# A change to a kernel

A Trainium2 kernel in raw Bass. Each change is traced through the code before it is run; then its result is given, and at the end why.

## The inputs

From the reference program:

~~~python
D_MODEL = 1024
BATCH = 1
SEQ = 512
DEPTH = 1
DEC_BATCH = 1
DEC_SEQ = 512
PAST_LEN = 128
D_MIX = D_MODEL
ATT_HEADS = 8
Q_LORA = 256
KV_LORA = 128
NOPE_DIM = 64
ROPE_DIM = 32
V_DIM = 64
QK_DIM = NOPE_DIM + ROPE_DIM
ATT_WIDTH = ATT_HEADS * V_DIM
HG_HEADS = 4
HG_KEY = 128
HG_VAL = 128
HG_KW = HG_HEADS * HG_KEY
HG_WIDTH = HG_HEADS * HG_VAL
D_FF = 4 * D_MODEL
PLE_DIM = 256
Q_BLOCK = 128
CHUNK = 64
ROPE_THETA = 10000.0
EPS = 1e-6
IN_SIZES = (Q_LORA, KV_LORA, ROPE_DIM, HG_KW, HG_KW, HG_KW, HG_WIDTH, HG_WIDTH)
IN_COLS = sum(IN_SIZES)
IN_SPLITS = tuple(int(s) for s in np.cumsum(IN_SIZES)[:-1])
kernel_name = 'hymba_mla_hgrn2_bidir_encoder'
_drawn_inputs = setup_inputs
def setup_inputs(seed: int = 0) -> dict:
    key = jax.random.key(seed)
    ks = jax.random.split(key, 22)
    f32 = jnp.float32
    def nrm(k, shape, scale):
        return jax.random.normal(k, shape, f32) * scale
    def gain(k, shape):
        return 1.0 + 0.01 * jax.random.normal(k, shape, f32)
    return {
        'x_prompt': nrm(ks[0], (BATCH, SEQ, D_MODEL), 1.0),
        'x_sample': nrm(ks[1], (DEC_BATCH, DEC_SEQ, D_MODEL), 1.0),
        'p_prompt': nrm(ks[2], (DEPTH, BATCH, SEQ, PLE_DIM), 1.0),
        'p_sample': nrm(ks[3], (DEPTH, DEC_BATCH, DEC_SEQ, PLE_DIM), 1.0),
        'norm_mix_pre': gain(ks[4], (DEPTH, D_MODEL)),
        'w_in': nrm(ks[5], (DEPTH, D_MODEL, IN_COLS), D_MODEL ** -0.5),
        'q_norm': gain(ks[6], (DEPTH, Q_LORA)),
        'w_uq': nrm(ks[7], (DEPTH, Q_LORA, ATT_HEADS * QK_DIM), Q_LORA ** -0.5),
        'kv_norm': gain(ks[8], (DEPTH, KV_LORA)),
        'w_ukv': nrm(ks[9], (DEPTH, KV_LORA, ATT_HEADS * (NOPE_DIM + V_DIM)), KV_LORA ** -0.5),
        'att_out_norm': gain(ks[10], (DEPTH, ATT_WIDTH)),
        'hg_lb': nrm(ks[11], (2, DEPTH, HG_KW), 0.5),
        'hg_out_norm': gain(ks[12], (DEPTH, HG_WIDTH)),
        'w_o': nrm(ks[13], (DEPTH, D_MIX, D_MODEL), D_MIX ** -0.5),
        'norm_mix_post': gain(ks[14], (DEPTH, D_MODEL)),
        'norm_mlp_pre': gain(ks[15], (DEPTH, D_MODEL)),
        'w_up': nrm(ks[16], (DEPTH, D_MODEL, D_FF), D_MODEL ** -0.5),
        'w_down': nrm(ks[17], (DEPTH, D_FF, D_MODEL), D_FF ** -0.5),
        'norm_mlp_post': gain(ks[18], (DEPTH, D_MODEL)),
        'w_ple': nrm(ks[19], (DEPTH, PLE_DIM, D_MODEL), PLE_DIM ** -0.5),
        'w_ple_gate': nrm(ks[20], (DEPTH, D_MODEL, D_MODEL), D_MODEL ** -0.5),
        'norm_ple': gain(ks[21], (DEPTH, D_MODEL)),
    }
def setup_inputs(seed=0):
    import zlib
    import numpy as np
    out = dict(_drawn_inputs(seed))
    spreads = {}
    factors = {'norm_mix_pre': 5.705,
     'q_norm': 22.994,
     'kv_norm': 18.524,
     'att_out_norm': 200.0,
     'hg_out_norm': 40.702,
     'norm_mix_post': 38.855,
     'norm_mlp_pre': 139.894,
     'norm_mlp_post': 189.742,
     'norm_ple': 200.0}
    for name, (base, spread) in spreads.items():
        noise = np.random.default_rng([zlib.crc32(name.encode()), seed]).standard_normal(out[name].shape)
        drawn = base * np.exp(spread * noise) if base else spread * noise
        out[name] = __import__('jax').numpy.asarray(drawn.astype(out[name].dtype))
    for name, factor in factors.items():
        out[name] = (out[name] * factor).astype(out[name].dtype)
    return out
~~~

## The kernel

This version passes the check below. Parts that the changes do not touch are left out, as marked.

~~~python
from contextlib import ExitStack
import numpy as np
import concourse.bass as bass
from concourse import mybir
F32 = mybir.dt.float32
F32R = mybir.dt.float32r
I32 = mybir.dt.int32
U8 = mybir.dt.uint8
ALU = mybir.AluOpType
ACT = mybir.ActivationFunctionType
AX = mybir.AxisListType
P = 128
BANK = 512
BANKS = 8
SEQ = 512
T = 1024
# ... lines 17 to 20 left out
Q_LORA, KV_LORA, ROPE, NOPE, VD = 256, 128, 32, 64, 64
QK = NOPE + ROPE
AH = 8
HH = 4
HK = 128
LATENT = Q_LORA + KV_LORA + ROPE
# ... lines 27 to 37 left out
def trunk_kernel(nc, x, p, norm_mix_pre, w_in, w_uq, w_ukv, att_out_norm, hg_lb, hg_out_norm,
                 w_o, norm_mix_post, norm_mlp_pre, w_up, w_down, norm_mlp_post, w_ple, w_ple_gate, norm_ple,
                 rope_cos, rope_sin, latent_gain, y):
    with ExitStack() as top:
# ... lines 42 to 57 left out
        recur = sb(top, "recur", [P, TT, HH, HK])
# ... lines 59 to 62 left out
        k_rope = sb(top, "k_rope", [ROPE, T])
# ... lines 64 to 85 left out
        placed, job_dve, job_act, gains_in = (sem(top, n) for n in ("placed", "job_dve", "job_act", "gains_in"))
        JOBS_DVE, JOBS_ACT = 4 + 16 + 4, 16 + 4
        def front_of():
# ... lines 89 to 91 left out
            for j in range(HH):
# ... lines 93 to 96 left out
            for j in range(HH):
# ... lines 98 to 120 left out
            slots += [("kt", 0), ("kt", 1), ("kv", 0), ("kv", 1), ("o", 0), ("o", 1)]
            after = {("kt", 0): 1, ("kv", 1): 1}
            after.update({slot: 2 for slot in slots if slot[0] == "lv" and slot[2] == 1})
            more = {("kv", 0): 1, ("kt", 1): 1, ("o", 0): 1, ("o", 1): 1}
            first_chunk = chunks.index((fill[0][0], 0))
            placed_x, taken = {}, first_chunk
            for j in range(HH):
# ... lines 128 to 132 left out
            def columns(unit):
# ... lines 134 to 136 left out
                if kind == "rope":
                    return 3 * P, ROPE
                if kind in ("q", "f", "b"):
                    return LATENT + "qfb".index(kind) * HH * P + j * P, P
                return LATENT + 3 * HH * P + (kind == "hg") * BANK, BANK
# ... lines 142 to 159 left out
            lb_raw, lb_exp, lb_inv, lb_soft, lb, lb_rest = (
                at(n, [P, 2 * HH], F32, small_at + 128 + 32 * i)
# ... lines 162 to 180 left out
            SUM_BANK, SPREAD_BANKS, HALVES = 6, [6, 7], [slice(0, BANK), slice(BANK, 2 * BANK)]
# ... lines 182 to 184 left out
            cos = at("cos", [P, SEQ], F32, scratch_at + 28672)
            sin = at("sin", [P, SEQ], F32, scratch_at + 30720)
# ... lines 187 to 196 left out
            rot = at("rot", [P, T], F32, scratch_at + 36864)
# ... lines 198 to 201 left out
            def halves(buf, g, l, query, chunk=0, chunks=CHUNKS, forward_first=False):
                size = 1 << l
                first, step = (SEQ, size - SEQ) if query else (0, SEQ + size)
                if forward_first:
                    first, step = (size, SEQ - size)
                return bass.AP(buf[:, :, :, :].tensor, g * 2 * SEQ + first + chunk * P,
                               [[part, P], [2 * size, chunks * P // (2 * size)], [step, 2], [1, size]])
            def factors(g, l, query):
# ... lines 210 to 213 left out
                first, step = (0, dirs + 1) if query else (1, dirs - 1)
                return bass.AP(tensor, base + first, [[width, P], [2, SEQ >> (l + 1)], [step, 2], [0, 1 << l]])
            loaded = [sem(top, f"x_w_loaded{i}") for i in range(RAW)]
            (w_high_made, w_low_made, done, gain_loaded, consts, levelled, squared,
             mean_made, rstd_made, xn_made, transposed, high_made, split, lb_loaded, lb_step, sig_made, lat_made,
# ... lines 219 to 225 left out
            (lgain_loaded, latent_squared, sums_full, l_mean_made, l_rstd_made, normed, p4_loaded, rope_step, q_roped, k_roped,
             job_full, q_sq_added, diag_made, spread_full) = (sem(top, "p4_" + n) for n in (
                 "lgain_loaded", "squared", "sums_full", "mean", "rstd", "normed", "loaded", "rope_step", "q_roped",
                 "k_roped", "full", "q_sq_added", "diag", "spread"))
            (k_made, k_sum_made, total_made, q_made, level_full, level_read, q_decayed, kt_full, kt_made,
             kv_full, state_made, o_full, o_read, k_picked) = (sem(top, "hg_" + n) for n in (
                 "k_made", "k_sum_made", "total_made", "q_made", "level_full", "level_read", "q_decayed",
                 "kt_full", "kt_made", "kv_full", "state_made", "o_full", "o_read", "k_picked"))
# ... lines 234 to 243 left out
            def bank_read(pe, unit, i):
# ... lines 245 to 253 left out
                else:
                    pe.wait_ge(lat_made, 2 * (j + 3 * (kind == "rope")) + i + 1)
            q_scale = float(QK) ** -0.5
            jobs = [("q_rope", 0, 0), ("q", 0, 0), ("q", 0, 1), ("q_rope", 0, 1), ("q", 1, 0), ("q", 1, 1),
                    ("q_rope", 1, 0), ("q", 2, 0), ("q", 2, 1), ("q_rope", 1, 1), ("q", 3, 0), ("q", 3, 1)]
            jobs += [("k", m, h) for m in range(4) for h in range(2)]
            jobs += [("v", i, 0) for i in range(TT)]
            JOB_BANKS = [6, 7, 2, 3, 0, 1, 4, 5]
            swap = [(r + ROPE // 2) % ROPE for r in range(ROPE)]
            def readers(n):
                kinds = [k for k, _, _ in jobs[:n + 1]]
                tiles = kinds.count("v")
                both = kinds.count("q") + kinds.count("k")
                return kinds.count("q_rope") + both + (tiles + 1) // 2, both + tiles // 2
            def sp_front(sp):
                def load(n):
                    if n >= XTILES:
                        return
                    if n >= RAW:
                        sp.wait_ge(w_low_made, n - RAW + 1)
                    unit, _ = tiles_x[n]
                    width = columns(unit)[1]
                    raw = w_raw[:, n % RAW, :]
                    if unit[0] not in wide:
                        raw = raw.rearrange("p (k c) -> p k c", k=4)[:, :, 0:width]
                    sp.dma_start(raw, weight_x(n)).then_inc(loaded[n % RAW], 16)
                for t in range(TT):
                    sp.dma_start(x_tile[:, t, :], x[t * P:(t + 1) * P, :]).then_inc(x_loaded[t], 16)
                    if t == 0:
                        sp.dma_start(gain[:, :], row(norm_mix_pre)).then_inc(gain_loaded, 16)
                    if t == 2:
                        sp.dma_start(lb_raw[:, :], hg_lb).then_inc(lb_loaded, 16)
                        sp.dma_start(lgain[:, :], latent_gain).then_inc(lgain_loaded, 16)
                    if t in (3, 4, 5, 6):
                        load(t - 3)
                for n in range(RAW, XTILES):
                    load(n)
                last = HH - 1
                uq = w_uq.rearrange("(k p) (h c) -> p k h c", p=P, h=AH)
                ukv = w_ukv.rearrange("p (h two c) -> p h two c", h=AH, two=2)
                sp.wait_ge(level_full, (last + 1) * 2 * L1)
                for k in range(2):
                    sp.dma_start(wq[:, k, AH * NOPE:].rearrange("p (h c) -> p h c", h=AH),
                                 uq[:, k, :, NOPE:QK]).then_inc(p4_loaded, 16)
                    sp.dma_start(wq[:, k, 0:AH * NOPE].rearrange("p (h c) -> p h c", h=AH),
                                 uq[:, k, :, 0:NOPE]).then_inc(p4_loaded, 16)
                sp.wait_ge(state_made, 12 * HH)
# ... lines 301 to 306 stand in the diff
                for m in range(2):
                    sp.wait_ge(q_roped, 2 * (m + 1))
                    for h in range(4):
                        sp.dma_start(q_t[NOPE:QK, 4 * m + h, :],
                                     q_rope[h * ROPE:(h + 1) * ROPE, m, :]).then_inc(placed, 16)
                sp.wait_ge(hg_made, 4 * 2)
                sp.dma_start(gain[:, 0:HH * HK], row(hg_out_norm)).then_inc(gains_in, 16)
                sp.dma_start(gain[:, HH * HK:], row(att_out_norm)).then_inc(gains_in, 16)
                sp.wait_ge(w_low_made, XTILES)
                sp.wait_ge(k_roped, 1)
                sp.dma_start(k_t4[NOPE:QK, :, :], k_rope[:, :].unsqueeze(1).broadcast_to([ROPE, AH, T])).then_inc(placed, 16)
            def pool_front(pool):
                def low(n):
                    if n >= XTILES:
                        return
                    unit, _ = tiles_x[n]
                    pool.wait_ge(w_high_made, n + 1)
                    if unit[0] == "rope":
                        raw, high, out = (t.rearrange("p (k c) -> p k c", k=4)[:, :, 0:ROPE] for t in (
                            w_raw[:, n % RAW, :], wx_high[n % XPAIRS][:, :], wx_low[n % XPAIRS][:, :]))
                    else:
                        raw, high, out = w_raw[:, n % RAW, :], wx_high[n % XPAIRS][:, :], wx_low[n % XPAIRS][:, :]
                    pool.tensor_tensor(out, raw, high.bitcast(F32), ALU.subtract).then_inc(w_low_made, 1)
                def root(t):
                    pool.wait_ge(mean_made, t + 1)
                    pool.tensor_tensor(rstd[:, t:t + 1], mean[:, t:t + 1], minus_half[:, 0:1],
                                       ALU.pow).then_inc(rstd_made, 1)
                def keys_of(j, g):
                    f = z[:, 1:3, g * SEQ:(g + 1) * SEQ]
                    pool.wait_ge(z_made, 6 * j + 5 + g)
                    if j:
                        pool.wait_ge(kt_full, 4 * (j - 1) + 2 * g + 2)
                    pool.tensor_tensor(kk[:, g, :, :], ones[:, 0:1].unsqueeze(1).broadcast_to([P, 2, SEQ]),
                                       f, ALU.subtract).then_inc(k_made, 1)
                    pool.wait_ge(k_made, j * 2 + g + 1)
                    pool.tensor_tensor(k_sum[:, g, :], kk[:, g, 0, :], kk[:, g, 1, :],
                                       ALU.add).then_inc(k_sum_made, 1)
                def totals_of(j, g):
                    if j:
                        pool.wait_ge(state_made, 12 * (j - 1) + 6 * g + 6)
                    for l in range(1, L1):
                        n = SEQ >> l
# ... lines 349 to 377 left out
                pool.wait_ge(consts, 2)
                root(0)
                root(1)
                root(2)
                root(3)
                low(0)
                root(4)
                low(1)
                for t in range(5, TT):
                    root(t)
                for unit, k in chunks[:first_chunk]:
                    if unit[0] in wide or k % 2 == 0:
                        low(tile_at[unit, k if unit[0] in wide else k // 2] + XAHEAD)
                    if unit == ("v", 1) and k in (1, 3):
                        keys_of(0, k // 2)
                    if unit == ("v", 1) and k in (5, 7):
                        totals_of(0, (k - 5) // 2)
                for j in range(HH):
                    for slot in slots:
                        if slot[0] == "lv" and slot[2] == 1:
                            decay_keys(j, slot[1])
                        if j < HH - 1:
                            if slot[0] == "kt":
                                keys_of(j + 1, slot[1])
                            if slot[0] == "o":
                                totals_of(j + 1, slot[1])
                        for unit, k in placed_x[j, slot]:
                            if unit[0] in wide or k % 2 == 0:
                                low(tile_at[unit, k if unit[0] in wide else k // 2] + XAHEAD)
                        if (j, slot) == (3, ("lv", 0, 1)):
                            pool.wait_ge(latent_squared, 2)
                            pool.tensor_tensor(latent_sq[:, 0, :], latent_sq[:, 0, :], latent_sq[:, 1, :],
                                               ALU.add).then_inc(q_sq_added, 1)
                        if (j, slot) == (3, ("lv", 2, 1)):
                            pool.wait_ge(l_mean_made, 2)
                            pool.tensor_tensor(l_rstd[:, :], l_mean[:, :], minus_half[:, 0:2 * TT],
                                               ALU.pow).then_inc(l_rstd_made, 1)
                for k in range(2):
                    latent_weight_low("wq", wq, wq_high, wq_low, k)
                for k in range(2):
                    latent_weight_low("wkv", wkv, wkv_high, wkv_low, k)
                steps_of = 0
                for kind, m, h in jobs:
# ... lines 421 to 427 stand in the diff
                def high(n):
                    if n >= XTILES:
                        return
                    unit, _ = tiles_x[n]
                    act.wait_ge(loaded[n % RAW], 16 * (n // RAW + 1))
                    if n >= XPAIRS:
                        act.wait_ge(done, ended["tile", n - XPAIRS])
                    raw, out = w_raw[:, n % RAW, :], wx_high[n % XPAIRS][:, :]
                    if unit[0] == "rope":
                        raw, out = (t.rearrange("p (k c) -> p k c", k=4)[:, :, 0:ROPE] for t in (raw, out))
                    act.activation(out, raw, ACT.Copy).then_inc(w_high_made, 1)
                def square(t):
                    act.wait_ge(x_loaded[t], 16)
                    if t:
                        act.wait_ge(squared, t)
                    act.activation(junk[:, :], x_tile[:, t, :], ACT.Square,
                                   accum_out=ssq[:, t:t + 1]).then_inc(squared, 1)
                def turned(t):
                    for b in range(2):
                        act.wait_ge(transposed, 2 * t + b + 1)
                        act.activation(h_high[:, 4 * b:4 * b + 4, t * P:(t + 1) * P],
                                       ps[:, 4 + 2 * (t % 2) + b, :].rearrange("p (k t) -> p k t", k=4),
                                       ACT.Copy).then_inc(high_made, 1)
                def evict(unit):
                    kind, j = unit
                    for i, bank in enumerate(banks_x[unit]):
                        if kind == "v" and i % 2:
                            continue
                        act.wait_ge(done, ended["bank", unit, i])
                        if kind == "v":
                            act.activation(hg_vg[:, 0, 4 * j + i, :], ps[:, bank, :], ACT.Copy).then_inc(v_act, 1)
                        elif kind in ("lat", "rope"):
                            half = slice(i * BANK, (i + 1) * BANK)
                            out = latent[:, j, half] if kind == "lat" else k_rope[:, half]
                            act.activation(out, ps[0:out.shape[0], bank, :], ACT.Copy).then_inc(lat_made, 1)
                        else:
                            n = sig_index(unit, i)
                            if n >= 2:
                                sig_taken(act, n - 2)
                            else:
                                act.wait_ge(xn_made, TT)
                            act.activation(sig[:, n % 2, :], ps[:, bank, :], ACT.Sigmoid).then_inc(sig_made, 1)
                def pick_keys(j, l, g):
# ... lines 471 to 478 left out
                def latent_square(m):
                    act.wait_ge(lat_made, 2 * m + 2)
# ... lines 481 to 483 left out
                def latent_high(n):
                    m, h = LAT_PARTS[n]
                    act.wait_ge(normed, n + 1)
                    act.activation(lat_high[m][:, HALVES[h]], latent[:, m, HALVES[h]], ACT.Copy).then_inc(w_high_made, 1)
# ... lines 488 to 517 left out
                for j in range(HH):
                    for slot in slots:
# ... lines 520 to 525 left out
                        elif slot[0] == "kt":
# ... lines 527 to 531 left out
                        elif slot[0] == "o":
                            g = slot[1]
                            act.wait_ge(o_full, 2 * j + g + 1)
                            act.activation(recur[:, CHUNKS * g:CHUNKS * (g + 1), j, :],
                                           ps[:, 4 + g, :].rearrange("p (c v) -> p c v", c=CHUNKS),
                                           ACT.Copy).then_inc(o_read, 1)
                        for unit in late:
                            evict(unit)
                        if j == 3 and slot in square_slots:
                            if slot == square_slots[0]:
                                act.wait_ge(o_full, 2 * j)
                            latent_square(square_slots.index(slot))
                        if j == 3 and slot == ("kt", 1):
                            act.wait_ge(kt_full, 4 * HH)
                            for n in range(4):
                                latent_high(n)
                        if j == 3 and slot == ("kv", 0):
                            act.wait_ge(p4_loaded, 16 * 4)
                            for k in range(2):
                                latent_weight_high(wq, wq_high, k)
                        if j == 3 and slot in diag_slots:
                            if slot == diag_slots[0]:
                                act.wait_ge(l_rstd_made, 1)
                            for n in range(4):
                                latent_diag(4 * diag_slots.index(slot) + n)
                        late = []
                        for unit, k in placed_x[j, slot]:
                            if unit[0] in wide or k % 2 == 0:
                                high(tile_at[unit, k if unit[0] in wide else k // 2] + XAHEAD)
                            if k == (7 if unit[0] in wide else 3):
                                late.append(unit)
                for unit in late:
                    evict(unit)
                act.wait_ge(o_full, 2 * HH)
                for n in range(4, 6):
                    latent_high(n)
                act.wait_ge(p4_loaded, 16 * 8)
                for k in range(2):
                    latent_weight_high(wkv, wkv_high, k)
                for n, (kind, m, h) in enumerate(jobs):
                    if kind in "qk":
                        act.wait_ge(job_full, n + 1)
                        out = (q_t if kind == "q" else k_t4)[0:NOPE, 2 * m, HALVES[h]]
                        act.activation(out, ps[0:NOPE, JOB_BANKS[n % BANKS], :], ACT.Copy,
# ... lines 576 to 581 stand in the diff
            def dve_front(dve):
                def mean_of(t):
                    dve.wait_ge(squared, t + 1)
                    dve.tensor_scalar(mean[:, t:t + 1], ssq[:, t:t + 1], 1.0 / D, EPS, ALU.mult,
                                      ALU.add).then_inc(mean_made, 1)
                def scale(t):
                    dve.wait_ge(rstd_made, t + 1)
                    if t >= 2:
                        dve.wait_ge(transposed, 2 * (t - 2) + 2)
                    dve.scalar_tensor_tensor(out=xn[:, t % 2, :], in0=x_tile[:, t, :], scalar=rstd[:, t:t + 1],
                                             in1=gain[:, :], op0=ALU.mult, op1=ALU.mult).then_inc(xn_made, 1)
                def low_of(t):
                    for b in range(2):
                        dve.wait_ge(high_made, 2 * t + b + 1)
                        here = (slice(None), slice(4 * b, 4 * b + 4), slice(t * P, (t + 1) * P))
                        dve.tensor_tensor(h_low[here],
                                          ps[:, 4 + 2 * (t % 2) + b, :].rearrange("p (k t) -> p k t", k=4),
                                          h_high[here].bitcast(F32), ALU.subtract).then_inc(split, 1)
                def evict(unit):
                    kind, j = unit
                    for i, bank in enumerate(banks_x[unit]):
                        half = slice(i * BANK, (i + 1) * BANK)
                        if kind == "v" and i % 2:
                            dve.wait_ge(done, ended["bank", unit, i])
                            dve.tensor_copy(hg_vg[:, 0, 4 * j + i, :], ps[:, bank, :]).then_inc(v_dve, 1)
                        elif kind == "q":
                            n = sig_index(unit, i)
                            dve.wait_ge(sig_made, n + 1)
                            if j:
                                dve.wait_ge(level_full, (j - 1) * (2 * L1) + 2)
                            dve.tensor_tensor(z[:, 0, half], ps[:, bank, :], sig[:, n % 2, :],
                                              ALU.mult).then_inc(z_made, 1)
                        elif kind in ("f", "b"):
                            n, d = sig_index(unit, i), "fb".index(kind)
                            dve.wait_ge(sig_made, n + 1)
                            if j:
                                dve.wait_ge(k_decayed[1], (j - 1) * LEVELS + 1)
                            col = slice(d * HH + j, d * HH + j + 1)
                            dve.tensor_scalar(z[:, 1 + d, half], sig[:, n % 2, :], lb_rest[:, col], lb[:, col],
                                              ALU.mult, ALU.add).then_inc(z_made, 1)
                        elif kind == "hg":
                            n = sig_index(unit, i)
                            dve.wait_ge(sig_made, n + 1)
                            if j == 0 and i == 0:
                                dve.wait_ge(k_decayed[1], (HH - 1) * LEVELS + 1)
                            dve.tensor_tensor(hg_vg[:, 1, 4 * j + i, :], ps[:, bank, :], sig[:, n % 2, :],
                                              ALU.mult).then_inc(hg_made, 1)
                def queries_of(j, g):
                    q = bass.AP(z[:, :, :].tensor, g * SEQ, [[3 * T, P], [0, 2], [1, SEQ]])
                    if j:
                        dve.wait_ge(o_full, 2 * (j - 1) + g + 1)
# ... lines 633 to 663 left out
                def states(j, g):
                    for i in range(3):
                        for d in range(2):
# ... lines 667 to 675 left out
                            dve.scalar_tensor_tensor(out=state[:, g, d, i, :], in0=state[:, g, d, i - 1, :],
                                                     scalar=totals[:, g, col:col + 1], in1=bank, op0=ALU.mult,
                                                     op1=ALU.add).then_inc(state_made, 1)
                def latent_means():
                    dve.wait_ge(sums_full, 1)
                    for n, width in ((0, Q_LORA), (1, KV_LORA)):
                        dve.tensor_scalar(l_mean[:, n * TT:(n + 1) * TT], ps[:, SUM_BANK, n * TT:(n + 1) * TT], 1.0 / width,
                                          EPS, ALU.mult, ALU.add).then_inc(l_mean_made, 1)
                def latent_low(n):
                    m, h = LAT_PARTS[n]
                    dve.wait_ge(w_high_made, high_at["lat", n])
                    dve.tensor_tensor(lat_low[:, m, HALVES[h]], latent[:, m, HALVES[h]],
                                      lat_high[m][:, HALVES[h]].bitcast(F32), ALU.subtract).then_inc(lat_low_made, 1)
                def latent_scaled(m, h):
# ... lines 690 to 692 left out
                    dve.scalar_tensor_tensor(out=latent[:, m, HALVES[h]], in0=latent[:, m, HALVES[h]],
# ... lines 694 to 726 left out
                    low_of(t)
                    if t < 6:
                        scale(t + 2)
                dve.wait_ge(lb_step, 2)
                dve.reciprocal(lb_inv[:, :], lb_exp[:, :]).then_inc(lb_step, 1)
                dve.wait_ge(lb_step, 3)
                dve.tensor_tensor(lb_soft[:, :], lb_exp[:, :], lb_inv[:, :], ALU.mult).then_inc(lb_step, 1)
                dve.wait_ge(lb_step, 4)
                dve.tensor_tensor(lb[:, :], lb_soft[:, :], lb_soft[:, :], ALU.subtract).then_inc(lb_step, 1)
                dve.wait_ge(lb_step, 5)
                dve.tensor_scalar(lb_rest[:, :], lb[:, :], -1.0, 1.0, ALU.mult, ALU.add).then_inc(lb_step, 1)
                dve.wait_ge(lb_step, 6)
                for unit in units[:unit_at["v", 1]]:
                    evict(unit)
                queries_of(0, 0)
                queries_of(0, 1)
                late = [("v", 1)]
                for j in range(HH):
                    for slot in slots:
                        if late and late[0][0] == "hg":
                            evict(late.pop())
                        if slot == ("kq", 0) and j:
                            queries_of(j, 0)
                            queries_of(j, 1)
                        if slot[0] == "kq":
                            own_scores(j, slot[1])
                        elif slot[0] == "lv":
                            level(j, slot[1], slot[2])
                            if j == 3 and slot == ("lv", 2, 0):
                                latent_means()
                            if j == 3 and slot[1] == 5:
                                for m in range(2):
                                    latent_scaled(m, slot[2])
                            if j == 3 and slot == ("lv", 6, 1):
                                for h in range(2):
                                    latent_scaled(2, h)
                        elif slot[0] == "kv":
                            states(j, slot[1])
                            if j == 3 and slot[1]:
                                for n in range(4):
                                    latent_low(n)
                        for unit in late:
                            evict(unit)
# ... lines 770 to 779 stand in the diff
                        dve.wait_ge(job_full, n + 1)
                        dve.wait_ge(o_full, 2 * HH)
                        buf, out = rot[:, HALVES[h]], q_rope[:, m, HALVES[h]]
                        if m:
                            dve.wait_ge(q_roped, 2 * (m - 1) + h + 1)
                        dve.stream_shuffle(buf, bank, swap).then_inc(rope_step, 1)
                        dve.wait_ge(rope_step, step + 1)
                        dve.scalar_tensor_tensor(out=out, in0=bank, scalar=q_scale, in1=cos[:, :], op0=ALU.mult,
                                                 op1=ALU.mult).then_inc(job_dve, 1)
                        dve.scalar_tensor_tensor(out=buf, in0=buf, scalar=q_scale, in1=sin[:, :], op0=ALU.mult,
                                                 op1=ALU.mult).then_inc(rope_step, 1)
                        step += 2
                        roped += 1
                    elif kind in "qk":
                        dve.wait_ge(job_full, n + 1)
# ... lines 795 to 815 stand in the diff
                def chunk(unit, k, turns=()):
                    kind, j = unit
                    banks = banks_x[unit]
                    if kind in wide or k % 2 == 0:
                        pe.wait_ge(w_low_made, tile_at[unit, k if kind in wide else k // 2] + 1)
                    if kind in wide:
                        n = tile_at[unit, k]
                        wh, wl = wx_high[n % XPAIRS][:, :], wx_low[n % XPAIRS][:, :]
                        for i in range(4):
                            if k == 0:
                                free(unit, i)
                                if kind == "v":
                                    pe.wait_ge(split, 2 * (4 * j + i) + 2)
                            rows = slice((4 * j + i) * P, (4 * j + i + 1) * P)
                            made = three_passes(pe, ps[:, banks[i], :], h_high[:, k, rows], h_low[:, k, rows], wh, wl,
                                                k == 0, k == KD - 1)
                            if i == 3 or k == 7:
                                made.then_inc(done, 1)
                            for t in turns if i == 0 else ():
                                turn(t)
                        return
                    n, width = tile_at[unit, k // 2], columns(unit)[1]
                    for kd in (2 * k, 2 * k + 1):
                        cols = slice(kd % 4 * P, kd % 4 * P + width)
                        for i in range(2):
                            if kd == 0:
                                free(unit, i)
                                if j == 0 and kind == "q":
                                    pe.wait_ge(split, 2 * (4 * i + 3) + 2)
                            half = slice(i * BANK, (i + 1) * BANK)
                            made = three_passes(pe, ps[0:width, banks[i], :], wx_high[n % XPAIRS][:, cols],
                                                wx_low[n % XPAIRS][:, cols], h_high[:, kd, half], h_low[:, kd, half],
                                                kd == 0, kd == KD - 1)
                            if kd == KD - 1 or (kd == 3 and i == 1):
                                made.then_inc(done, 1)
                def free(unit, i):
                    bank = banks_x[unit][i]
                    if bank in last_unit:
                        before, n = last_unit[bank]
                        bank_read(pe, before, n)
                    elif bank >= 4:
                        pe.wait_ge(split, 2 * (TT - 2 + (bank - 4) // 2) + bank % 2 + 1)
# ... lines 858 to 889 left out
                def keys_turned(j, g):
                    pe.wait_ge(k_decayed[g], j * LEVELS + LEVELS)
                    if g == 0 and j == HH - 1:
# ... lines 893 to 919 left out
                def outputs(j, g):
# ... lines 921 to 931 left out
                    last.then_inc(o_full, 1)
                def latent_sums():
                    pe.wait_ge(state_made, 12 * (HH - 1))
# ... lines 935 to 951 left out
                def product_of(n, kind, m, h):
# ... lines 953 to 957 left out
                    elif n < BANKS and b < 6:
                        pe.wait_ge(o_read, 2 * (HH - 1) + b - 4 + 1)
                    elif n < BANKS:
                        pe.wait_ge(state_made, 12 * HH)
# ... lines 962 to 970 left out
                    if kind == "k":
                        cols = slice(m * P, (m + 1) * P)
                        return three_passes(pe, out, wkv_high[:, 0, cols], wkv_low[:, 0, cols], lat_high[2][:, HALVES[h]],
                                            lat_low[:, 2, HALVES[h]], True, True)
                    first = m * P + (AH * NOPE if kind == "q_rope" else 0)
                    cols = slice(first, first + P)
                    for k in range(2):
                        last = three_passes(pe, out, wq_high[:, k, cols], wq_low[:, k, cols], lat_high[k][:, HALVES[h]],
                                            lat_low[:, k, HALVES[h]], k == 0, k == 1)
# ... lines 980 to 987 left out
                step = {"kq": own, "lv": level, "kt": keys_turned, "kv": products, "o": outputs}
                for j in range(HH):
                    for slot in slots:
                        step[slot[0]](j, *slot[1:])
# ... lines 992 to 1008 left out
        def back_of():
# ... lines 1010 to 1222 left out
            hg_ssq, hg_mean, hg_rstd = (at(n, [P, TT * HH], F32, stat_at + 800 + 128 * i)
                                        for i, n in enumerate(("hg_ssq", "hg_mean", "hg_rstd")))
            def score_parts(step):
                t, h = step // AH, step % AH
                parts = []
                if step == 1:
                    parts.append(("q", 0, 1))
                if 1 <= step <= AH:
                    parts.append(("k", 0, (step + 3) % AH))
# ... lines 1232 to 1238 left out
            score_at = {part: n for n, part in enumerate(part for step in range(STEPS) for part in score_parts(step))}
# ... lines 1240 to 1247 left out
            att_gain = gain[:, HH * HK:]
# ... lines 1249 to 1488 left out
            def recurrent_parts(step):
                t, h = step // AH, step % AH
# ... lines 1491 to 1536 left out
            def pool_attention(pool):
# ... lines 1538 to 1540 left out
                def hgrn_part(t, part):
                    tile = recur[:, t, :, :]
                    if part == 0:
                        pool.wait_ge(hg_rstd_made, t + 1)
                        pool.tensor_tensor(tile, tile, hg_rstd[:, t * HH:(t + 1) * HH].unsqueeze(2).broadcast_to([P, HH, HK]),
                                           ALU.mult).then_inc(hg_scaled, 1)
                    if part == 1:
                        pool.wait_ge(hg_scaled, t + 1)
                        pool.tensor_tensor(tile, tile, hg_vg[:, 1, t, :].rearrange("p (h v) -> p h v", h=HH),
                                           ALU.mult).then_inc(hg_gated, 1)
                    if part == 2:
                        pool.wait_ge(hg_gated, t + 1)
                        pool.tensor_tensor(tile, tile, gain[:, 0:HH * HK].rearrange("p (h v) -> p h v", h=HH),
                                           ALU.mult).then_inc(hg_done, 1)
                pool.wait_ge(gains_in, 32)
                for s in range(STEPS):
# ... lines 1557 to 1559 left out
                    if h == 3:
                        cols = slice(t * HH, (t + 1) * HH)
                        pool.wait_ge(hg_mean_made, t + 1)
                        pool.tensor_tensor(hg_rstd[:, cols], hg_mean[:, cols], minus_half[:, 0:HH],
# ... lines 1564 to 1571 left out
            def dve_attention(dve):
# ... lines 1573 to 1580 left out
                def norm_mean(t):
                    dve.wait_ge(squared6, t + 1)
                    dve.tensor_scalar(mean6[:, t:t + 1], ssq6[:, t:t + 1], 1.0 / HW, EPS, ALU.mult, ALU.add).then_inc(mean6_made, 1)
# ... lines 1584 to 1587 left out
                def hgrn_mean(t):
                    cols = slice(t * HH, (t + 1) * HH)
                    dve.wait_ge(hg_squared, t + 1)
                    dve.tensor_reduce(hg_ssq[:, cols], square_hg[:, :].rearrange("p (h v) -> p h v", h=HH), AX.X,
                                      ALU.add).then_inc(hg_summed, 1)
                    dve.wait_ge(hg_summed, t + 1)
                    dve.tensor_scalar(hg_mean[:, cols], hg_ssq[:, cols], 1.0 / HK, EPS, ALU.mult,
                                      ALU.add).then_inc(hg_mean_made, 1)
# ... lines 1596 to 1963 left out
            def dve_tail(dve):
# ... lines 1965 to 1972 left out
                def sums7(h):
                    four = slice(4 * h, 4 * h + 4)
                    dve.wait_ge(squared7, 8 * h + 8)
                    dve.scalar_tensor_tensor(out=sum7[:, four], in0=ssq7a[:, four], scalar=D * EPS, in1=ssq7b[:, four],
                                             op0=ALU.add, op1=ALU.add).then_inc(sum7_made, 1)
                def add7(t):
# ... lines 1979 to 1981 left out
                    dve.scalar_tensor_tensor(out=x_res[:, t, :], in0=total[:, t, :], scalar=rstd7[:, t:t + 1],
                                             in1=x_res[:, t, :], op0=ALU.mult, op1=ALU.add).then_inc(added7, 1)
                def means7x(t):
                    two = slice(t, t + 2)
                    dve.wait_ge(squared7x, t + 2)
                    dve.tensor_scalar(mean7x[:, two], ssq7x[:, two], 1.0 / D, EPS, ALU.mult,
                                      ALU.add).then_inc(mean7x_made, 1)
# ... lines 1989 to 1995 left out
                def first_sum(b):
# ... lines 1997 to 2004 left out
                    dve.tensor_tensor(first_tile(b), p1_kept[:, b, :], ps[:, 2 + b % 2, :],
                                      ALU.add).then_inc(first_added, 1)
                def low_and_sums(t):
# ... lines 2008 to 2015 left out
                    dve.tensor_tensor(s1_raw[here], s1_raw[here],
                                      ps[:, bank + 1, :].rearrange("p (k t) -> p k t", k=4), ALU.add).then_inc(s_step, 1)
# ... lines 2018 to 2040 left out
                def hidden_sum(b):
# ... lines 2042 to 2044 left out
                    dve.tensor_tensor(hid_sum[:, :], comb[b % 2][:, :], hid22[b], ALU.add).then_inc(hid_summed, 1)
                def down_weight_sum(n):
# ... lines 2047 to 2058 left out
                    dve.tensor_tensor(sum_tile(n), raw_tile(one), raw_tile(two),
                                      ALU.subtract if name in minus else ALU.add).then_inc(w_sum_made, 1)
                def operand_sum(n):
# ... lines 2062 to 2073 left out
                    dve.tensor_tensor(op_sum[n % 2], one[k], two[k],
                                      ALU.subtract if name == "m7" else ALU.add).then_inc(op_sum_made, 1)
# ... lines 2076 to 2092 left out
                def add_out(name, i, quad):
# ... lines 2094 to 2107 left out
                    dve.tensor_tensor(out, left, ps[:, banks_of(s)[i], :],
                                      ALU.subtract if less else ALU.add).then_inc(out_dve, 1)
                def means8(h):
                    four = slice(4 * h, 4 * h + 4)
                    dve.wait_ge(squared8, 4 * h + 4)
                    dve.tensor_scalar(mean8[:, four], ssq8[:, four], 1.0 / D, EPS, ALU.mult,
                                      ALU.add).then_inc(mean8_made, 1)
                def add8(t):
# ... lines 2116 to 2120 left out
                    dve.tensor_tensor(x_res[:, t, :], x_res[:, t, :], total[:, t, :], ALU.add).then_inc(added8, 1)
# ... lines 2122 to 2132 left out
                def sum9_of(tiles, squares):
                    dve.wait_ge(squared9, squares)
                    dve.scalar_tensor_tensor(out=sum9[:, tiles], in0=ssq9a[:, tiles], scalar=EPS, in1=ssq9b[:, tiles],
                                             op0=ALU.add, op1=ALU.add).then_inc(sum9_made, 1)
                def add9(t):
                    dve.wait_ge(rstd9_made, max(1, t - 2))
                    dve.wait_ge(scaled9, 8 * (t // 4) + 4 + t % 4 + 1)
                    for n in range(2):
                        here = x_res[:, t, n * BANK:(n + 1) * BANK]
                        dve.scalar_tensor_tensor(out=here, in0=gate[:, n, t % 4, :], scalar=rstd9[:, t:t + 1], in1=here,
                                                 op0=ALU.mult, op1=ALU.add).then_inc(added9, 1)
# ... lines 2144 to 2192 left out
                s_sum(s4_raw, s4_raw, a12_low, ALU.add, 8)
# ... lines 2194 to 2205 left out
                for b in range(BLOCKS):
# ... lines 2207 to 2211 left out
                    dve.tensor_tensor(u2[:, :], kept, ps[:, late_bank(b, 0), :], ALU.add).then_inc(u_made, 1)
# ... lines 2213 to 2218 left out
                    dve.tensor_tensor(u3[:, :], u2[:, :], ps[:, late_bank(b, 1), :], ALU.add).then_inc(u_made, 1)
# ... lines 2220 to 2223 left out
                    dve.tensor_tensor(comb1[:, :], u3[:, :], ps[:, late_bank(b, 2), :], ALU.add).then_inc(comb_made, 1)
                    dve.tensor_tensor(u2[:, :], u2[:, :], ps[:, late_bank(b, 2), :], ALU.add).then_inc(u_made, 1)
# ... lines 2226 to 2229 left out
                    dve.tensor_tensor(comb[b % 2][:, :], u3[:, :], ps[:, late_bank(b, 3), :], ALU.add).then_inc(comb_made, 1)
# ... lines 2231 to 2239 left out
                    dve.tensor_tensor(comb[2 + b % 2][:, :], u2[:, :], ps[:, late_bank(b, 4), :], ALU.add).then_inc(comb_made, 1)
# ... lines 2241 to 2454 left out
def rope_tables():
    inverse = np.float32(1.0) / np.float32(10000.0) ** (np.arange(0, ROPE, 2, dtype=np.float32) / np.float32(ROPE))
    angle = np.arange(SEQ, dtype=np.float32)[:, None] * inverse[None, :]
    cos, sin = np.cos(angle).T, np.sin(angle).T
    return (np.ascontiguousarray(np.tile(np.concatenate([cos, cos]), (P // ROPE, 1))),
            np.ascontiguousarray(np.tile(np.concatenate([-sin, sin]), (P // ROPE, 1))))
def lay_out(inputs):
# ... lines 2462 to 2469 left out
    out['hg_lb'] = np.ascontiguousarray(a['hg_lb'].reshape(2 * HH, HK).T)
# ... lines 2471 to 2484 left out
~~~

## The check

Each version is built for the chip and then run in the instruction-level simulator with its race detector on. The run must end, and the outputs must be finite and agree with the reference within bounds. A version can fail by a data race, a semaphore race, a deadlock, NaN or inf, wrong values, a read of memory that it has not written, or a refusal by the build. The simulator fills memory that was never written with NaN and refuses most reads of bytes that still belong to an earlier tile.

## Change 1, to the kernel above

~~~diff
--- before.py
+++ after.py
@@ -301,6 +301,7 @@
                 sp.wait_ge(p4_loaded, 16 * 4)
                 sp.dma_start(cos[:, :], rope_cos).then_inc(p4_loaded, 16)
                 sp.dma_start(sin[:, :], rope_sin).then_inc(p4_loaded, 16)
+                sp.wait_ge(p4_loaded, 16 * 6)
                 sp.wait_ge(o_full, 2 * HH)
                 for k in range(2):
                     sp.dma_start(wkv[:, k, :].rearrange("p (h c) -> p h c", h=AH), ukv[:, :, k, :]).then_inc(p4_loaded, 16)
@@ -421,7 +422,7 @@
                     if kind == "q_rope":
                         steps_of += 1
                         out, buf = q_rope[:, m, HALVES[h]], rot[:, HALVES[h]]
-                        pool.wait_ge(rope_step, 2 * steps_of)
+                        pool.wait_ge(rope_step, 5 + 2 * steps_of)
                         pool.wait_ge(job_dve, readers(jobs.index((kind, m, h)))[0])
                         pool.tensor_tensor(out, out, buf, ALU.add).then_inc(q_roped, 1)
             def act_front(act):
@@ -576,6 +577,8 @@
                                        scale=q_scale if kind == "q" else 1.0).then_inc(job_act, 1)
                     elif kind == "v" and m % 2:
                         act.wait_ge(job_full, n + 1)
+                        if m == 1:
+                            act.wait_ge(q_roped, 4)
                         act.activation(v_att[:, m, :], ps[:, JOB_BANKS[n % BANKS], :], ACT.Copy).then_inc(job_act, 1)
                         if m == 5:
                             act.activation(lb_exp[:, 0:1], minus_half[:, 0:1], ACT.Exp)
@@ -770,10 +773,21 @@
                         late = [unit for unit, k in placed_x[j, slot] if k == (7 if unit[0] in wide else 3)]
                 for unit in late:
                     evict(unit)
-                step, roped = 0, 0
                 for n in range(4, 6):
                     latent_low(n)
-                dve.wait_ge(p4_loaded, 16 * 8)
+                dve.wait_ge(p4_loaded, 16 * 6)
+                dve.wait_ge(lat_made, 8)
+                dve.wait_ge(o_full, 2 * HH)
+                kr, kt = k_rope[:, :], rot[0:ROPE, :]
+                dve.stream_shuffle(kt, kr, swap).then_inc(rope_step, 1)
+                dve.wait_ge(rope_step, 1)
+                for g in range(2):
+                    dve.tensor_tensor(kr[:, HALVES[g]], kr[:, HALVES[g]], cos[0:ROPE, :], ALU.mult).then_inc(rope_step, 1)
+                    dve.tensor_tensor(kt[:, HALVES[g]], kt[:, HALVES[g]], sin[0:ROPE, :], ALU.mult).then_inc(rope_step, 1)
+                dve.wait_ge(rope_step, 5)
+                dve.tensor_tensor(kr, kr, kt, ALU.add).then_inc(k_roped, 1)
+                dve.wait_ge(k_roped, 1)
+                step, roped = 5, 0
                 for n, (kind, m, h) in enumerate(jobs):
                     bank = ps[:, JOB_BANKS[n % BANKS], :]
                     if kind == "q_rope":
@@ -795,21 +809,10 @@
                         out = (q_t if kind == "q" else k_t4)[0:NOPE, 2 * m + 1, HALVES[h]]
                         dve.tensor_scalar(out, ps[NOPE:2 * NOPE, JOB_BANKS[n % BANKS], :], q_scale if kind == "q" else 1.0,
                                           None, ALU.mult).then_inc(job_dve, 1)
-                        if n == 12:
-                            dve.wait_ge(q_roped, 4)
-                            dve.wait_ge(lat_made, 8)
-                            kr, kt = k_rope[:, :], rot[0:ROPE, :]
-                            dve.stream_shuffle(kt, kr, swap).then_inc(rope_step, 1)
-                            dve.wait_ge(rope_step, step + 1)
-                            for g in range(2):
-                                dve.tensor_tensor(kr[:, HALVES[g]], kr[:, HALVES[g]], cos[0:ROPE, :],
-                                                  ALU.mult).then_inc(rope_step, 1)
-                                dve.tensor_tensor(kt[:, HALVES[g]], kt[:, HALVES[g]], sin[0:ROPE, :],
-                                                  ALU.mult).then_inc(rope_step, 1)
-                            dve.wait_ge(rope_step, step + 5)
-                            dve.tensor_tensor(kr, kr, kt, ALU.add).then_inc(k_roped, 1)
                     elif m % 2 == 0:
                         dve.wait_ge(job_full, n + 1)
+                        if m == 0:
+                            dve.wait_ge(q_roped, 4)
                         dve.tensor_copy(v_att[:, m, :], bank).then_inc(job_dve, 1)
             def pe_front(pe):
                 last_unit = {}
~~~

### Trace

1. The diff, hunk by hunk.
 - SP: a wait `p4_loaded >= 96` between the cos/sin loads and the wkv loads.
 - Pool: the wait for each q_rope sum changes from `2 * steps_of` to `5 + 2 * steps_of` on `rope_step`.
 - ACT: at the v job with m == 1 it waits `q_roped >= 4` before writing `v_att[:, 1, :]`.
 - DVE, before the job loop: the start wait drops from `p4_loaded` 128 to 96. Waits on `lat_made` 8 and `o_full` 8 are added, and the k_rope rotation runs there on `k_rope`, `rot[0:32]`, `cos` and `sin`. `step` starts at 5.
 - DVE, in the loop: the n == 12 block goes, and v job m == 0 gains `q_roped >= 4`.

2. `p4_loaded` counts. SP issues four wq DMAs (64), waits 64, then issues cos and sin (96). It now waits 96, waits `o_full` 8, and issues two wkv DMAs (128). Could a wkv completion stand in for a cos or sin completion at DVE's wait for 96? SP issues neither wkv DMA until all 96 have arrived, so no. The Trainium skill's DMA page warns that two DMAs in flight may fill each other's count, and only a full count proves landing; here 96 is the full count of everything issued so far. ACT's wait for 64 is still protected by SP's older wait, and ACT's wait for 128 is the final total.

3. Who needed DVE's dropped wait for 128? The printed DVE work after it reads PSUM, `cos`, `sin`, `rot`, and `k_rope`. It never reads `wkv`; ACT makes the high part after its own `p4_loaded` 128 wait. The wkv data therefore loses no printed guard.

4. The first read of `k_rope`. ACT evicts lat 0, 1, 2 and rope, two halves each, so `lat_made` ends at 8. `bank_read` uses `2 * (j + 3 * (kind == "rope")) + i + 1`, which gives 8 for the last rope half. DVE's wait for 8 covers all 1024 columns. No other printed instruction reads or changes `k_rope` before SP's broadcast, and that waits `k_roped` 1.

5. The first write of `rot`, at scratch + 36864. Does an earlier tenant still live there? The old first writer was q_rope job 0, behind `job_full` 1 and `o_full` 8. The new one has `o_full` 8 but not `job_full` 1. Work lying between those points is Pool's `wq` low splits and PE's first product. Their wq, wkv and latent operands must survive into the jobs while `rot` is already being written, so they cannot share its bytes. The hgrn outputs are finished at `o_full` 8, and the spread results were consumed by `latent_scaled` earlier on DVE. The left-out allocation lines cannot be checked further.

6. The rotation itself. The shuffle writes `kt` from `kr` and raises `rope_step` to 1; DVE waits 1. Four products, two halves on each of two buffers, raise it to 5. Each half is [32, 512] against `cos[0:32]` or `sin[0:32]`, [32, 512]. DVE waits 5, adds into `kr`, raises `k_roped` to 1 and waits 1. The Trainium skill's Vector page says the pipeline flush does not make a read after write on the same engine safe; each such read here has its semaphore. All SBUF operands start at partition 0, so no pair of inputs straddles quadrants. In-place `kr` and `kt` products keep identical shapes and element positions.

7. The first job after it. Job 0 shuffles into `rot[:, 0:512]`, all 128 partitions. The preceding add read `rot[0:32]`, and `dve.wait_ge(k_roped, 1)` closes that overwrite.

8. `rope_step` in the jobs:
 - Job 0: shuffle gives 6, DVE waits `step + 1` = 6, the sin product gives 7; Pool waits 5 + 2 = 7.
 - Job 3: 8 and 9; Pool waits 9.
 - Job 6: 10 and 11; Pool waits 11.
 - Job 9: 12 and 13; Pool waits 13.
 All increments come from DVE, whose queue is strict FIFO. With the old Pool number, k-block increments could have satisfied it; with the offset they cannot. `job_dve` is untouched by the k block, so `readers(...)` still counts 1 for job 0. For job 9 there are 4 q_rope and 6 q jobs, giving 10 on DVE.

9. The `rot` reuse between q jobs: m = 1, h = 0 waits `q_roped` 1 and m = 1, h = 1 waits 2. Pool produces them in job order. Both halves are protected as Pool reads them.

10. The removed block carried `q_roped` 4, `lat_made` 8 and two `rope_step` waits. The last three reappear earlier. The first protected DVE's reuse of `rot` and, by queue order, everything after job 12. Does `v_att` share bytes with `rot`, cos or sin? Its address is left out. If it does, DVE's m = 0 write now waits `q_roped` 4, and m = 2, 4, 6 follow in its queue. ACT's m = 1 write waits it too, and m = 3, 5, 7 follow. `q_roped` 4 needs `rope_step` 13 and the job 9 `job_dve`, hence the last cos, sin and rot uses, with the k block earlier still. Both writers are ordered.

11. SP's broadcast into `k_t4[64:96]`. Formerly `k_roped` came after DVE's job 12. Now it comes early, but SP has already waited `q_roped` 4, `hg_made` 8 and `w_low_made` XTILES. Jobs 10 and 11 on PE may therefore still be running, reading wq and latent parts. Would `k_t4` overlay those? The address lines are left out, and nothing printed says so. ACT's and DVE's job writes to `k_t4` use partitions 0 to 63, disjoint from the DMA's 64 to 95.

12. Deadlock. DVE's early wait needs SP's cos/sin, which needs `state_made` 48, finished by DVE's last `states`, and four wq loads. `o_full` 8 needs PE outputs fed by work already issued. ACT at job 21 needs `q_roped` 4, which needs jobs up to 9; job 9 reuses bank 7, freed by job 1 on ACT and DVE. DVE at job 20 needs the same. Neither gate feeds jobs 0 to 9, so no cycle closes.

13. PSUM. The moved block touches no bank, and no `JOB_BANKS` reader count moves. Values: the same rotation runs on the same data, so numbers should match.

14. Weighing. No printed access loses its order and no count is met by the wrong increment. The riskiest new access is the early full-width write to `rot[0:32]`, ordered after its old tenants by `dve.wait_ge(o_full, 2 * HH)` and before job 0 by `dve.wait_ge(k_roped, 1)`. The residual doubt is a hidden overlay under `k_t4`, now possibly written before jobs 10 and 11 end. The forecast is that the version passes.

Verdict before the run: it passes the check (chance of passing: 83 in 100).

### Result

The version passed the check.

## Why change 1 passed

A near version failed with a data race:

~~~text
RaceCondition: Single-core race (core 0)
WRITE(v_att_51) without proper synchronization with prior op READ(rot_123) which is Pool instruction #192, but this WRITE is only synchronized with Pool instructions through #191.
Prior Instruction I-4678 :  PL TensorTensor wait:S[job_dve]>=7 out=[dt.float32@q_rope_122_set+1024:[[2048, 128], [1, 512]]] in=[dt.float32@q_rope_122_set+1024:[[2048, 128], [1, 512]], dt.float32@rot_123_set:[[1024, 128], [1, 512]]] op=AluOpType.add  update:S[p4_q_roped]++1
Current Instruction I-6307 : DVE TensorCopy wait:S[p4_full]>=25 out=[dt.float32@v_att_51_set+2048:[[4096, 128], [1, 512]]] in=[dt.float32@ps_set+3072:[[4096, 128], [1, 512]]]  update:S[job_dve]++1
~~~

From that version to this one:

~~~diff
--- before.py
+++ after.py
@@ -578,4 +578,6 @@
                     elif kind == "v" and m % 2:
                         act.wait_ge(job_full, n + 1)
+                        if m == 1:
+                            act.wait_ge(q_roped, 4)
                         act.activation(v_att[:, m, :], ps[:, JOB_BANKS[n % BANKS], :], ACT.Copy).then_inc(job_act, 1)
                         if m == 5:
@@ -810,4 +812,6 @@
                     elif m % 2 == 0:
                         dve.wait_ge(job_full, n + 1)
+                        if m == 0:
+                            dve.wait_ge(q_roped, 4)
                         dve.tensor_copy(v_att[:, m, :], bank).then_inc(job_dve, 1)
             def pe_front(pe):
~~~

The most fragile point is the removed `n == 12` block. Its `dve.wait_ge(q_roped, 4)` ordered more than the k rotation: every later DVE write to `v_att` followed it in DVE's queue. ACT's v writes were covered in the old kernel through `job_full`: job 21 reuses job 13's bank, which DVE frees only after that block.

The near version moved the block without that wait. DVE's last `q_roped` wait was then `2 * (m - 1) + h + 1` = 2, at job 9. The message shows the consequence. I-4678 is Pool's third sum (job 6: `job_dve>=7`, `q_rope` +1024, so m = 1, h = 0) reading `rot`. I-6307 is DVE's copy for m = 4 (`p4_full>=25`, job 24, `v_att` +2048). The write is ordered only through Pool #191 and the read is #192, so `v_att` and `rot` share bytes.

The new lines restore the order. DVE waits `q_roped` 4 at m = 0, ahead of m = 2, 4, 6. ACT waits it at m = 1, ahead of m = 3, 5, 7. Count 4 means all four Pool sums have finished reading `rot`. An ACT race without its gate is likely for any overlapping tile, but was not run. The deciding rule, that a write reusing shared bytes needs proper synchronization with the prior read of them, comes from the message.

The trace in hindsight. The forecast was right. Step 10 decided it: it asked whether `v_att` overlays `rot` and found both writers behind `q_roped` 4. The near version's message confirms the overlap, whose addresses are left out.

Step 5 is false where it says the "wq, wkv and latent operands must survive into the jobs". The q products read `wq_high`, `wq_low`, `lat_high` and `lat_low`, never raw `wq`, so that argument does not keep raw `wq` off `rot`. Step 14 ranks the early `rot` write as riskiest, while the failure shown nearby was `v_att` over `rot`.

Steps 5, 10 and 11 rested on left-out addresses. The pass shows no reported conflict from the early `rot` write or the earlier `k_t4` broadcast in the simulator; neither is settled for the chip.

To carry over. When a block with a wait is moved earlier on an in-order queue, list every later write on that engine, and on engines it releases through bank reuse, that the wait also ordered. Check each against readers of bytes it may overlay, even under another buffer name.
